# A change to a kernel

A Trainium2 kernel in raw Bass. Each change is traced through the code before it is run; then its result is given, and at the end why.

## The inputs

From the reference program:

~~~python
D_MODEL = 1024
BATCH = 1
SEQ = 256
DEPTH = 2
GRID_W = 64
CTX_LEN = 256
N_MIXERS = 3
EXPAND = 2
E_WIDTH = EXPAND * D_MODEL
HEAD_DIM = 128
N_Q_HEADS = E_WIDTH // HEAD_DIM
N_KV_HEADS = max(1, N_Q_HEADS // 4)
Q_PER_KV = N_Q_HEADS // N_KV_HEADS
KV_WIDTH = N_KV_HEADS * HEAD_DIM
WINDOW = 128
ATTN_BLOCK = 128
ROPE_THETA = 10000.0
S5_GROUP = 16
S5_GROUPS = E_WIDTH // S5_GROUP
S5_STATE = 64
S5_CHUNK = 128
HG_HEAD_DIM = 128
HG_HEADS = E_WIDTH // HG_HEAD_DIM
HG_CHUNK = 64
ATTN_IN = 2 * E_WIDTH + 2 * KV_WIDTH
S5_IN = 2 * E_WIDTH
HG_IN = 5 * E_WIDTH
NORM_EPS = 1e-5
NEG_INF = -1e30
HEAD_DIM_2 = 64
ATT_WIDTH = D_MODEL // 2
ML_WIDTH = D_MODEL // 4
POOL_WIDTH = D_MODEL - ATT_WIDTH - ML_WIDTH
MIX_WIDTH = ATT_WIDTH + ML_WIDTH + POOL_WIDTH
ATT_HEADS = ATT_WIDTH // HEAD_DIM_2
ATT_KV_HEADS = ATT_HEADS // 4
KV_WIDTH_2 = ATT_KV_HEADS * HEAD_DIM_2
ML_HEADS = ML_WIDTH // HEAD_DIM_2
POOL_WINDOWS = (2, 4, 8, 16)
POOL_GROUPS = len(POOL_WINDOWS)
CHUNK = 128
def setup_inputs(seed=0):
    out = dict(first_inputs(seed))
    for name, value in second_inputs(seed + 1).items():
        if name != "x":
            out[name + "_2"] = value
    return out
def setup_inputs(seed=0):
    import zlib
    import numpy as np
    out = dict(_drawn_inputs(seed))
    spreads = {}
    factors = {'ctx': 8.0,
     'c_ctx': 4.889,
     'ada_b': 8.0,
     'attn_w_in': 2.894,
     'attn_sink': 8.0,
     's5_w_in': 4.371,
     's5_lam_re': 64.0,
     's5_lam_im': 64.0,
     's5_log_step': 64.0,
     's5_b_re': 64.0,
     's5_b_im': 64.0,
     's5_c_re': 64.0,
     's5_c_im': 64.0,
     's5_d': 4.801,
     's5_glu_w': 8.0,
     's5_glu_b': 8.0,
     'norm_mix_2': 3.134,
     'q_norm_2': 8.0,
     'k_norm_2': 8.0,
     'ml_norm_2': 8.0,
     'pool_scale_2': 2.8,
     'norm_ffn_2': 2.759}
    for name, (base, spread) in spreads.items():
        noise = np.random.default_rng([zlib.crc32(name.encode()), seed]).standard_normal(out[name].shape)
        drawn = base * np.exp(spread * noise) if base else spread * noise
        out[name] = jnp.asarray(drawn.astype(out[name].dtype))
    for name, factor in factors.items():
        out[name] = (out[name] * factor).astype(out[name].dtype)
    return out
~~~

## The kernel

This version passes the check below. Parts that the changes do not touch are left out, as marked.

~~~python
import math
from contextlib import ExitStack
import concourse.bass as bass
from concourse import mybir
F32 = mybir.dt.float32
F32R = mybir.dt.float32r
ALU = mybir.AluOpType
ACT = mybir.ActivationFunctionType
AX_X = mybir.AxisListType.X
MUL, ADD, SUB, MAX, MIN = ALU.mult, ALU.add, ALU.subtract, ALU.max, ALU.min
D = 1024
# ... lines 12 to 17 stand in the diff
    def count(self, by, keys):
        self.n += by
        for k in keys:
            self.at[k] = self.n
    def counted(self):
        self.plan, self.at, self.n = self.at, {}, 0
class Op:
    def __init__(self, eng, inst, by):
        self.eng, self.inst, self.by = eng, inst, by
# ... lines 27 to 33 left out
class Eng:
    def __init__(self, name, e, marks):
        self.name, self.e, self.met, self.own, self.marks = name, e, {}, None, marks
# ... lines 37 to 40 left out
    def wait_ge(self, sig, key):
        if self.e is not None:
            self._ge(sig, sig.plan[key])
    def wait_own(self):
        if self.e is not None:
            self._ge(*self.own)
    def mark(self, name):
        self.marks[name, self.name] = self.own
    def wait_mark(self, name):
        if self.e is not None:
            for other in ("pe", "act", "dve", "pool"):
                if self.marks["plan"][name, other] is not None:
                    self._ge(*self.marks["plan"][name, other])
# ... lines 54 to 58 left out
    def tt(self, out, a, b, op):
        return self.op(lambda e: e.tensor_tensor(out, a, b, op))
    def ts(self, out, a, s1, s2, op0, op1=None):
        if s2 is None:
            return self.op(lambda e: e.tensor_scalar(out, a, s1, None, op0))
        return self.op(lambda e: e.tensor_scalar(out, a, s1, s2, op0, op1))
# ... lines 65 to 76 left out
    def act(self, out, a, func, bias=0.0, scale=1.0, accum=None):
        if accum is None:
            return self.op(lambda e: e.activation(out, a, func, bias=bias, scale=scale))
        return self.op(lambda e: e.activation(out, a, func, bias=bias, scale=scale, accum_out=accum))
# ... lines 81 to 86 left out
class Ring:
    def __init__(self, aps):
        self.aps, self.plan, self.of = aps, None, {}
        self.reset()
# ... lines 91 to 96 left out
        while self.i in self.held:
# ... lines 98 to 113 left out
def step(gen, n=1):
    for _ in range(n):
        next(gen, None)
def rest(gen):
    for _ in gen:
        pass
# ... lines 120 to 122 left out
def build(nc, I, out):
    ctx = ExitStack()
    with ctx:
        def sb(name, n):
            return ctx.enter_context(nc.sbuf_tensor(name, [128, n], F32))
        signals, rings, marks = [], [], {"plan": None}
        def sig(name):
            signals.append(Signal(ctx.enter_context(nc.semaphore(name))))
            return signals[-1]
        def ring(aps):
            rings.append(Ring(aps))
            return rings[-1]
        mm_done = sig("mm_done")
        tr_done = sig("tr_done")
        act_evac = sig("act_evac")
        act_hi = sig("act_hi")
        act_exp = sig("act_exp")
        act_step = sig("act_step")
        dve_evac = sig("dve_evac")
        dve_lo = sig("dve_lo")
        dve_norm = sig("dve_norm")
        dve_step = sig("dve_step")
        pool_step = sig("pool_step")
# ... lines 146 to 150 left out
        PS = ring([b[:, :] for b in banks])
        XF = sb("X", 8 * 512)[:, :]
        X = XF.rearrange("p (k t) -> p k t", k=8)
# ... lines 154 to 159 left out
        mods = sb("MOD", 288)
        MODS = [mods[:, 2 * a:2 * a + 2 * n].rearrange("p (c s) -> p c s", s=2)
# ... lines 162 to 167 left out
        A = sb("A", AN)
# ... lines 169 to 171 left out
        def RA(a, b):
            if (a, b) not in rounded:
                rounded[a, b] = nc.alloc_sbuf_tensor_at(f"R{a}_{b}", [128, b - a], F32R, offset=a_at + 4 * a)[:, :]
            return rounded[a, b]
# ... lines 176 to 187 left out
        def load_panel(sp, key, w, k0, nk, c0, nco, *until):
            s = WR_.take(sp, key, *until)
            sp.dma(s[:, 0:nk * nco].rearrange("p (k c) -> p k c", k=nk),
                   w[k0 * 128:(k0 + nk) * 128, c0:c0 + nco].rearrange("(k p) c -> p k c", p=128)
                   ).then_inc(landed_w[WR_.of[key]], key)
# ... lines 193 to 196 left out
        class Lin:
            def __init__(self, name, w, K, c0, M, rhs, n, ready, freed, act=None, dve=None):
                self.name, self.w, self.K, self.c0, self.M, self.rhs, self.n = name, w, K, c0, M, rhs, n
                self.ready, self.freed, self.act_, self.dve_ = ready, freed, act, dve
                self.tiles = [(c, min(256, M - c), m) for c in range(0, M, 256) for m in range(0, min(256, M - c), 128)]
# ... lines 202 to 217 left out
            def act(self, act):
                for c, nco, m in self.tiles:
                    if self.act_:
                        act.wait_ge(mm_done, (self.name, c + m))
                        self.act_(act, (c + m) // 128, PS[self.name, c + m])
                    yield
            def dve(self, dve):
                for c, nco, m in self.tiles:
                    if self.dve_:
                        dve.wait_ge(mm_done, (self.name, c + m))
                        self.dve_(dve, (c + m) // 128, PS[self.name, c + m])
                    yield
            def pool(self, pool):
                for _ in self.tiles:
                    yield
        class Tile:
            def __init__(self, key, w, K, c, n, hi, lo, ready, freed, act=None, dve=None, after=None):
# ... lines 235 to 242 stand in the diff
                    for k0 in range(0, t.K, kk):
                        for k1 in range(0, kk, gk):
                            width = 256 if kk == 8 else 128
                            self.grs.append((t, k0, kk, k1, min(gk, kk - k1), (t.key[0], k0, t.c // width * width), width))
                self.end = {g[5]: (g[0].key, g[1] + g[3]) for g in self.grs}
            def groups(self, t):
                return [g for g in self.grs if g[0] is t]
            def more(self, t, g):
# ... lines 251 to 263 stand in the diff
                    yield
            def halves(self, g):
                t, k0, kk, k1, nk, pk, width = g
                co = t.c - pk[2]
                raw = panel(pk, kk, width)[:, k1:k1 + nk, co:co + 128]
                gh, gl = self.GR[t.key, k0 + k1]
                return [raw] + [x[:, 0:nk * 128].rearrange("p (k c) -> p k c", k=nk) for x in (gh, gl)]
            def act_hi(self, act, g):
                key = (g[0].key, g[1] + g[3])
                self.GR.take(act, key, (mm_done, key))
                raw, wh, wl = self.halves(g)
                act.wait_ge(*landed(g[5]))
                act.act(wh, raw, ACT.Copy).then_inc(act_hi, key)
            def make_lo(self, e, g, s):
                key = (g[0].key, g[1] + g[3])
                raw, wh, wl = self.halves(g)
                e.wait_ge(act_hi, key)
                e.tt(wl, raw, wh, SUB).then_inc(s, key)
            def act(self, act):
                ahead = iter(self.grs)
# ... lines 284 to 289 stand in the diff
                        while n < min(i + 2, len(self.grs)):
                            self.act_hi(act, next(ahead))
                            n += 1
# ... lines 293 to 299 left out
                    if j == len(self.tiles) - 1 and t.after:
                        t.after.act(act)
                    yield
# ... lines 303 to 308 stand in the diff
                        while n < min(i + 2, len(self.grs)):
                            self.make_lo(e, next(ahead), s)
                            n += 1
# ... lines 312 to 314 left out
            def lo_pieces(self, lows, t):
                for g in self.groups(t):
                    if lows:
                        next(lows)
                    if self.more(t, g):
                        yield
                    elif not self.fine:
# ... lines 322 to 327 stand in the diff
                        dve.wait_ge(mm_done, t.key)
                        t.dve(dve, PS[t.key])
                    if j and self.tiles[j - 1].after:
                        self.tiles[j - 1].after.dve(dve)
                    if j == len(self.tiles) - 1 and t.after:
                        t.after.dve(dve)
# ... lines 334 to 339 stand in the diff
                        self.tiles[j - 1].after.pool(pool)
                    if j == len(self.tiles) - 1 and t.after:
                        t.after.pool(pool)
# ... lines 343 to 348 stand in the diff
                        _, k0, kk, k1, nk, pk, width = g
                        key = (t.key, k0 + k1)
                        raw, wh, wl = self.halves(g)
                        pe.wait_ge(act_hi, key)
                        for k in range(nk):
                            kx = k0 + k1 + k
                            for sg, rk in t.ready(kx):
                                pe.wait_ge(sg, rk)
                            pe.mm(p, wh[:, k, :], t.hi(kx), kx == 0, False)
                            pe.mm(p, wh[:, k, :], t.lo(kx), False, False)
# ... lines 359 to 373 left out
        class LinTm:
            def __init__(self, name, w, c0, M, tiles, dst, Hs, ready):
                self.name, self.w, self.c0, self.M, self.tiles, self.dst, self.Hs, self.ready = \
                    name, w, c0, M, tiles, dst, Hs, ready
# ... lines 378 to 389 left out
            def act(self, act):
                for tt in self.tiles:
                    act.wait_ge(mm_done, (self.name, tt))
                    act.act(self.dst(tt), PS[self.name, tt][:, 0:self.M], ACT.Copy).then_inc(act_evac, (self.name, tt))
# ... lines 394 to 402 left out
        class Load:
# ... lines 404 to 416 left out
            def dve(self, dve):
# ... lines 418 to 420 left out
                for at in (40, 64, 136, 160, 184, 208):
                    dve.wait_ge(dve_step, "VT")
                    dve.ts(VT[:, at:at + 8], VT[:, at:at + 8], 1.0, None, ADD).then_inc(dve_step, "VT+1")
            def act(self, act):
                act.wait_ge(pool_step, "V0")
# ... lines 426 to 432 left out
                act.wait_ge(pool_step, "CS0")
# ... lines 434 to 436 left out
            def pool(self, pool):
                pool.memset(V[:, :, :], 0.0).then_inc(pool_step, "V0")
                pool.memset(CS[:, :], 0.0).then_inc(pool_step, "CS0")
# ... lines 440 to 442 left out
            def dve(self, dve):
                dve_turn_in(dve, "x", 4)
        def pe_turn_in(pe, name, src, n, ready):
            for tt in range(n):
                pe.wait_ge(*ready(tt))
                for k0 in (0, 4):
# ... lines 449 to 451 left out
                    x.then_inc(tr_done, (name, tt, k0))
        def dve_turn_in(dve, name, n):
            for tt in range(n):
                for k0 in (0, 4):
                    dve.wait_ge(tr_done, (name, tt, k0))
                    dve.copy(X[:, k0:k0 + 4, tt * 128:tt * 128 + 128],
                             PS[name, tt, k0].rearrange("p (k t) -> p k t", k=4)).then_inc(dve_evac, (name, tt, k0), (name, "in"))
        class Ada:
            def __init__(self, name, w, nch, c0, bias, M, flush=()):
                self.name, self.w, self.nch, self.c0, self.bias, self.M = name, w, nch, c0, bias, M
                self.n = nch // 2
                self.flush = (*flush, self.n - 1)
# ... lines 464 to 469 left out
            def pe(self, pe):
                pe.wait_ge(act_step, "CS")
                for i in range(self.n):
                    p = PS.take(pe, (self.name, i), (act_evac, (self.name, i)))
                    v = panel((self.name, i), 8, 256)
                    pe.wait_ge(*landed((self.name, i)))
                    for k in range(8):
# ... lines 477 to 482 stand in the diff
                        pe.wait_ge(act_evac, (self.name, j))
                        r = MROW[self.name, j]
# ... lines 485 to 488 left out
            def act(self, act):
                for i in range(self.n):
                    r = MROW.take(act, (self.name, i), (mm_done, (self.name, "t", i)))
                    act.wait_ge(mm_done, (self.name, i))
                    act.act(r, PS[self.name, i][:, 0:256], ACT.Copy).then_inc(act_evac, (self.name, i))
                    for j in self.turns(i):
# ... lines 495 to 497 left out
                        for m in range(2):
                            x = act.act(self.M[:, 2 * j + m, :], PS[key][:, 2 * m:2 * m + 2], ACT.Identity,
                                        bias=self.bias[:, 2 * j + m:2 * j + m + 1])
                            x.then_inc(act_evac, key, (self.name, "M"))
# ... lines 502 to 506 left out
        ADA = [Ada(f"ada{l}", I["ada_w"][l], 24, 0, VT[:, 32 + 24 * l:56 + 24 * l], MODS[l], (7,))
# ... lines 508 to 510 left out
        def rsqrt_dve(dve, dst, p, n, eps, key):
            dve.ts(dst, p, 1.0 / n, eps, MUL, ADD).then_inc(dve_evac, key)
            dve.wait_ge(act_step, key)
            dve.recip(dst, dst).then_inc(dve_step, key)
        def rsqrt_act(act, dst, key):
            act.wait_ge(dve_evac, key)
            act.act(dst, dst, ACT.Sqrt).then_inc(act_step, key)
        def sumsq_pe(pe, name, c0, SQ):
            p = PS.take(pe, (name, "ss"), (dve_evac, (name, "rs")))
            for k in range(8):
                pe.wait_ge(act_step, (name, "sq", k))
                pe.mm(p[:, c0:512], ones, SQ[:, k % 2, c0:512], k == 0, k == 7).then_inc(mm_done, (name, "ss", k))
        def sumsq_act(act, name, c0, SQ, ready):
            for k in range(8):
                act.wait_ge(*ready(k))
                if k > 1:
                    act.wait_ge(mm_done, (name, "ss", k - 2))
                act.act(SQ[:, k % 2, c0:512], X[:, k, c0:512], ACT.Square).then_inc(act_step, (name, "sq", k))
        SQG, ACC, DG, RT = H[:, 0:2, :], H[:, 2, :], H[:, 3, :], SM[:, 48:52]
        class Gather:
            def __init__(self, name, tiles, m, c0, squares):
                self.name, self.tiles, self.m, self.c0, self.squares = name, tiles, m, c0, squares
# ... lines 533 to 540 left out
            def dve(self, dve):
                m, c0 = self.m, self.c0
                if 1 <= m <= 5:
# ... lines 544 to 552 left out
                    dve.tt(ACC[:, c0:512], first[:, c0:512], x[:, c0:512], ADD).then_inc(dve_step, (self.name, "acc", m))
# ... lines 554 to 564 left out
        def gathered_dve(dve, name, c0, eps):
# ... lines 566 to 575 left out
        def spread_pe(pe, name, c0, last):
            p = PS.take(pe, (name, "rb"), last)
            pe.wait_ge(dve_step, (name, "dg"))
            pe.mm(p[:, c0:512], ones, DG[:, 0:512 - c0], True, True).then_inc(mm_done, (name, "rb"))
        class LayerNorm:
            def __init__(self, name, c0, g, bcol, SQ, RS, tiles):
                self.name, self.c0, self.g, self.bcol, self.SQ, self.RS, self.tiles = name, c0, g, bcol, SQ, RS, tiles
# ... lines 583 to 593 left out
            def act(self, act):
                yield
                sumsq_act(act, self.name, self.c0, self.SQ, lambda k: (dve_step, (self.name, "d", k)))
                rsqrt_act(act, self.RS[:, self.c0:512], (self.name, "rs"))
                yield
# ... lines 599 to 614 left out
        def dve_residual(dve, name, m, p, c0, MOD, gate, ready):
            for s in range(c0 // 256, 2):
                sl = slice(s * 256, s * 256 + 256)
# ... lines 618 to 622 left out
        class Item:
            def __init__(self, q, k, n, scale, sink, mask, ready, v, o, opens, close_act=None, close_dve=None):
                self.q, self.k, self.n, self.scale, self.sink, self.mask, self.ready = q, k, n, scale, sink, mask, ready
                self.v, self.o, self.opens, self.close_act, self.close_dve = v, o, opens, close_act, close_dve
        class Attention:
            def __init__(self, name, items, PB, PTB, SMX, closed):
# ... lines 629 to 729 left out
            def __init__(self, name, raw, table, perm, RO, ready, tab, cos="pool"):
                self.name, self.raw, self.table, self.perm, self.RO, self.ready, self.tab, self.cos = \
                    name, raw, table, perm, RO, ready, tab, cos
# ... lines 733 to 754 left out
            def act(self, act):
                pass
        def act_halves(act, name, hi, raw, n, ready, c0=0):
            for k in range(n):
                for s, key in ready(k):
                    act.wait_ge(s, key)
                act.act(hi[:, k, c0:], raw[:, k, c0:], ACT.Copy).then_inc(act_hi, (name, k))
        def dve_halves(dve, name, hi, lo, raw, n, c0=0):
            for k in range(n):
                dve.wait_ge(act_hi, (name, k))
                dve.tt(lo[:, k, c0:], raw[:, k, c0:], hi[:, k, c0:], SUB).then_inc(dve_lo, (name, k))
# ... lines 766 to 828 left out
        tiles = [tile1("k1", 0, m, 2048, k1_act(m), after=rope1("k1", 0, m, KT[:, m, 256:512])) for m in range(4)]
# ... lines 830 to 851 left out
            def act(self, act):
                act.wait_ge(SS.l_pt, "p")
            def dve(self, dve):
                dve.wait_ge(SS.l_pt, "p")
        AT1 = [attention1(g) for g in range(4)]
        for at in AT1:
# ... lines 858 to 860 left out
        def out_tile(name, w, K, m, hi, lo, n, c0, M, gate, ready, tx, norm, squares=True):
# ... lines 862 to 868 left out
            def act(self, act):
                act.wait_mark("at1")
                act_halves(act, "oo", OOH, OO, 16, lambda k: [])
            def dve(self, dve):
                dve.wait_ge(act_evac, ("ada0", "M"))
                dve_halves(dve, "oo", OOH, OOL, OO, 16)
# ... lines 875 to 892 left out
        SS = S5(nc, I, dict(locals()))
# ... lines 894 to 916 left out
            def act(self, act):
                act.wait_mark("s5")
                act_halves(act, "g", GH, G, 16, lambda k: [(act_step, ("gelu", k // 4, 1))])
            def dve(self, dve):
                dve.wait_mark("s5")
                dve_halves(dve, "g", GH, GL, G, 16)
# ... lines 923 to 936 left out
            def dve(self, dve):
                dve.wait_mark("ctx2")
                dve_turn_in(dve, "c2", 2)
# ... lines 940 to 953 left out
            def act(self, act):
                rsqrt_act(act, RT[:, 0:2], ("fin", "rs"))
# ... lines 956 to 1084 left out
        (self.mm_done, self.tr_done, self.act_evac, self.act_step, self.dve_evac, self.dve_step, self.pool_step) = [
            L[k] for k in ("mm_done", "tr_done", "act_evac", "act_step", "dve_evac", "dve_step", "pool_step")]
# ... lines 1087 to 1336 left out
        for key in self.panels(q):
# ... lines 1338 to 1474 left out
    def __init__(self, s5):
        self.s5 = s5
# ... lines 1477 to 1501 left out
        def tt(o, a, b, op, key=None):
            dve.wait_own()
            dve.tt(o, a, b, op).then_inc(s.dve_step, key)
        def ts(o, a, s1, s2, op0, op1=None, key=None):
            dve.wait_own()
            dve.ts(o, a, s1, s2, op0, op1).then_inc(s.dve_step, key)
# ... lines 1508 to 1557 left out
        ts(xr, xr, 1.0, None, ADD, key="abar")
        yield
class Setup2:
    def __init__(self, s5):
        self.s5 = s5
# ... lines 1563 to 1577 left out
        def tt(o, a, b, op):
            dve.wait_own()
            dve.tt(o, a, b, op).then_inc(s.dve_step)
# ... lines 1581 to 1627 left out
        for _ in range(9):
# ... lines 1629 to 1638 left out
        for _ in range(11):
# ... lines 1640 to 1650 left out
class Tables:
    def __init__(self, s5, A):
        s = self.s = s5
        XF = s.XF
# ... lines 1655 to 1772 left out
    def pool(self, pool):
        s = self.s
        yield
        for t in range(18):
            yield
            if t < 16:
                for h in range(2):
# ... lines 1780 to 1798 left out
                    pool.tt(TI, cv(1), pw(0), MUL).then_inc(s.pool_step)
                    pool.wait_for(x)
                    pool.tt(U1, cv(0), pw(1), MUL).then_inc(s.pool_step)
                    pool.wait_own()
                    pool.tt(TI, TI, U1, SUB).then_inc(s.pool_step, ("T", u))
            yield
class TablesDone:
    def __init__(self, s5):
        self.s = s5
# ... lines 1808 to 1811 left out
    def dve(self, dve):
        s = self.s
        dve.wait_ge(s.mm_done, ("K", 31))
        dve.wait_ge(s.l_ct[0], 30)
        dve.wait_ge(s.l_ct[1], 31)
        dve.wait_ge(s.l_kf, 15)
class Layer:
    def __init__(self, nc, I, L, l):
# ... lines 1820 to 1824 left out
        (mm_done, tr_done, act_evac, act_hi, act_exp, act_step, dve_evac, dve_lo, dve_norm, dve_step, pool_step) = [
            L[k] for k in ("mm_done", "tr_done", "act_evac", "act_hi", "act_exp", "act_step", "dve_evac", "dve_lo",
                           "dve_norm", "dve_step", "pool_step")]
# ... lines 1828 to 1830 left out
        c0, MOD, N = 256 * l, MODS[2 + l], f"b{l}"
# ... lines 1832 to 1841 left out
        SQ, RS = take3(2), take(512)
# ... lines 1843 to 1849 left out
        PB, PTB = ring([pb[0:2], pb[2:4], HP[0:2]]), ring([ptb, HP[2:4]])
        EB, WB = ring([eb[0:2], [eb[2], HP[4]]]), ring([wb, HP[5:7]])
        SMX = ring([take(8) for _ in range(4)])
# ... lines 1853 to 1857 left out
        RO, ROP = ring([take(512) for _ in range(5)]), ring([take(512) for _ in range(2)])
        S1 = take(16).rearrange("p (k s) -> p k s", s=2)
# ... lines 1860 to 1868 left out
        class Consts:
            def pool(self, pool):
                pool.wait_mark(N)
                pool.dma(ROPE2, I["rope2"]).then_inc(l_rope, "r")
                pool.dma(BAND, I["band"]).then_inc(l_band, "b")
                pool.dma(MT2, I["tri"]).then_inc(l_tri, "t")
                pool.dma(SEL[0:4, :], I["sel"]).then_inc(l_sel, "s")
# ... lines 1876 to 1940 stand in the diff
            def act(self, act):
                c, key = self.c, (self.name, "hq")
                rb = RO.take(act, key, (dve_step, (self.name, "hn")))
                act.wait_ge(*self.ready)
                act.act(rb[:, c:512], self.raw, ACT.Square).then_inc(act_step, key)
                rsqrt_act(act, rb[:, c:512], (self.name, "hr"))
# ... lines 1947 to 1951 left out
            def dve(self, dve):
                c, key = self.c, (self.name, "hq")
                rb = RO[key]
# ... lines 1955 to 1958 left out
                dve.stt(self.dst, self.raw, self.vcol, rb[:, c:512], MUL, MUL).then_inc(dve_step, (self.name, "hn"))
# ... lines 1960 to 1964 left out
        class Keys:
# ... lines 1966 to 1981 left out
            def act(self, act):
                for m in range(2):
                    act.wait_ge(mm_done, (N, "k", m))
                    act.act(KD[:, m, :], PS[N, "k", m], ACT.Copy).then_inc(act_evac, (N, "k", m))
# ... lines 1986 to 1992 left out
        class Gates:
# ... lines 1994 to 2006 left out
            def act(self, act):
                act.wait_ge(mm_done, (N, "g16"))
                act.act(G16, PS[N, "g16"][0:16, :], ACT.Copy).then_inc(act_evac, (N, "g16"))
                for d in range(2):
# ... lines 2011 to 2016 left out
                    act.act(tmp4, tmp4, ACT.Exp, scale=-1.0).then_inc(act_step)
# ... lines 2018 to 2060 left out
            def dve(self, dve):
                for d in range(2):
                    dve.wait_ge(tr_done, (N, "ac", d))
                    dve.copy(ACOL[:, d * 16:d * 16 + 16], PS[N, "ac", d][:, 0:16]).then_inc(dve_evac, (N, "ac", d))
# ... lines 2065 to 2170 left out
            def __init__(self, a):
                self.a = a
# ... lines 2173 to 2184 left out
            def act(self, act):
                key = (N, "pm", self.a)
                act.wait_ge(mm_done, key)
                act.act(PTP[:, self.a, c0:512], PS[key][:, c0:512], ACT.Copy).then_inc(act_evac, key)
        class PoolOut:
            def __init__(self, a):
                self.a = a
# ... lines 2192 to 2200 left out
            def dve(self, dve):
                a, key = self.a, (N, "po", self.a)
                dve.wait_ge(mm_done, key)
                dve.ts(MX[:, 6 + a, c0:512], PS[key][:, c0:512], vec(2, 24 + 2 * l + a), None, MUL
                       ).then_inc(dve_evac, key, (N, "mx", 6 + a))
# ... lines 2206 to 2220 left out
        class Mlstm:
# ... lines 2222 to 2235 left out
            def pe(self, pe):
                for n in range(NW + 2):
# ... lines 2238 to 2266 left out
                    if n < NW:
                        u, first, last, j, lo, hi = work[n]
# ... lines 2269 to 2272 left out
                    if n >= 2:
                        u, first, last, j, lo, hi = work[n - 2]
# ... lines 2275 to 2284 left out
            def act(self, act):
                for n in range(NW + 2):
                    if n == 0:
                        self.stab_act(act, 0)
                    if n < NW:
                        u, first, last, j, lo, hi = work[n]
# ... lines 2291 to 2301 left out
                    if n >= 2:
                        u, first, last, j, lo, hi = work[n - 2]
                        a, d = units[u]
                        if last:
                            key = (N, "em", a, d)
                            rb = RO.take(act, key, (dve_evac, (N, "num", a, d)) if d == 0 else (dve_step, (N, "hm", a, d)))
# ... lines 2308 to 2314 left out
            def pool(self, pool):
                for n in range(NW + 2):
                    if n < NW:
                        u, first, last, j, lo, hi = work[n]
# ... lines 2319 to 2326 left out
            def dve(self, dve):
                for n in range(NW + 2):
                    if n < NW:
                        u, first, last, j, lo, hi = work[n]
# ... lines 2331 to 2338 left out
                    if 1 <= n <= NW:
                        u, first, last, j, lo, hi = work[n - 1]
# ... lines 2341 to 2343 left out
                        if lo <= 128 * j < hi:
                            dve.wait_ge(pool_step, (N, "tri", n - 1))
# ... lines 2346 to 2350 left out
                    if n >= 2:
                        u, first, last, j, lo, hi = work[n - 2]
# ... lines 2353 to 2356 left out
            def close_sum(self, dve, a, d, n):
                rb, rc = RO[N, "em", a, d], RO[N, "den", a, d]
# ... lines 2359 to 2361 left out
                dve.tt(rb[:, c0:512], rc[:, c0:512], rb[:, c0:512], MAX).then_inc(dve_step, (N, "max", a, d))
                dve.wait_own()
                dve.recip(rb[:, c0:512], rb[:, c0:512]).then_inc(dve_step)
# ... lines 2365 to 2369 left out
                else:
                    dve.tt(rb[:, c0:512], pn[:, c0:512], rb[:, c0:512], MUL).then_inc(dve_evac, (N, "num", a, d))
                    dve.wait_own()
                    dve.tt(HM[:, a, c0:512], HM[:, a, c0:512], rb[:, c0:512], ADD).then_inc(dve_step, (N, "hm", a, d))
# ... lines 2374 to 2386 left out
        class LastHead:
            def __init__(self, a):
                self.a = a
            def pe(self, pe):
                hm_norm[self.a].pe(pe)
            def act(self, act):
                hm_norm[self.a].act(act)
            def dve(self, dve):
                mlstm.close_head(dve, self.a)
        MXH, MXL = [RV(a, 4096, 8) for a in (16384, 20480)]
        GRX = ring([(RA(a, a + 1024), RA(a + 1024, a + 2048)) for a in (24576, 26624, 28672)])
        class HalvesMX:
            def act(self, act):
                act.wait_mark(N + "mix")
                act_halves(act, N + "mx", MXH, MX, 8, lambda k: [], c0)
            def dve(self, dve):
                dve.wait_ge(act_evac, (f"ada{2 + l}", "t", 11))
                dve_halves(dve, N + "mx", MXH, MXL, MX, 8, c0)
        outp = Lin3([out_tile(N + "out", I["w_out_2"][l], 8, m, MXH[:, :, c0:512], MXL[:, :, c0:512], nc0, c0, MOD, 16,
# ... lines 2406 to 2421 stand in the diff
                act.act(s[:, 0:nc0], p, ACT.Silu).then_inc(act_evac, (N + "fg", m))
            return f
        def up_act(m):
            def f(act, p):
                act.wait_ge(dve_evac, (N + "fu", m))
                act.act(AFH[:, m, 0:nc0], SGB[N, "ff", m][:, 0:nc0], ACT.Copy).then_inc(act_hi, (N, "af", m))
            return f
        def up_dve(m):
            def f(dve, p):
                s = SGB[N, "ff", m][:, 0:nc0]
                dve.wait_ge(act_evac, (N + "fg", m))
                dve.tt(s, p, s, MUL).then_inc(dve_evac, (N + "fu", m))
                dve.wait_ge(act_hi, (N, "af", m))
                dve.tt(AFL[:, m, 0:nc0], s, AFH[:, m, 0:nc0], SUB).then_inc(dve_lo, (N, "af", m))
            return f
        def hk(k):
            return HHf[:, k, c0:512]
# ... lines 2439 to 2445 stand in the diff
                              act=lambda act, p, m=m: gate_act(m)(act, p[:, 0:nc0])))
            tiles.append(Tile((N + "fu", m), I["w_ffn_up_2"][l], 8, 128 * m, nc0, hk, lk, ht_ready, dve_evac,
# ... lines 2448 to 2463 stand in the diff
            on(kn[1])
            on(vm)
            on(kr[0])
# ... lines 2467 to 2470 left out
            for m in range(4):
                step(gq)
# ... lines 2473 to 2476 left out
            rest(on(lqm))
# ... lines 2478 to 2480 left out
            rest(on(lkm))
            on(qr[3])
            rest(on(lmo))
            steps = on(mlstm)
# ... lines 2485 to 2491 stand in the diff
                    else:
                        step(steps)
                    yield
            fill = filler()
            for i, _ in enumerate(on(attn)):
                step(fill, 2 if l or i % 3 == 2 else 1)
            rest(fill)
            on(LastHead(1))
            step(backlog, 2)
            e.mark(N + "mix")
            on(HalvesMX())
# ... lines 2503 to 2518 stand in the diff
    import numpy as np
    f = np.float32
    i = np.arange(128)
# ... lines 2522 to 2558 left out
    for g, w in enumerate((2, 4, 8, 16)):
        for t in range(256):
            lo, hi = max(t - w // 2, 0), min(t + w // 2, 256)
# ... lines 2562 to 2571 left out
def kernel(**inputs):
# ... lines 2573 to 2584 left out
    aps = {n: nc.dram_tensor("in_" + n, a.shape, _mybir.dt.from_np(a.dtype), kind="ExternalInput").ap()
# ... lines 2586 to 2590 left out
~~~

## The check

Each version is built for the chip and then run in the instruction-level simulator with its race detector on. The run must end, and the outputs must be finite and agree with the reference within bounds. A version can fail by a data race, a semaphore race, a deadlock, NaN or inf, wrong values, a read of memory that it has not written, or a refusal by the build. The simulator fills memory that was never written with NaN and refuses most reads of bytes that still belong to an earlier tile.

## Change 1, to the kernel above

~~~diff
--- before.py
+++ after.py
@@ -12,6 +12,7 @@
 ALPHA = 4.0 ** 0.25
 SLOT = 2048
 NSLOT = 4
+LOG=[]
 class Signal:
     def __init__(self, sem):
         self.sem, self.n, self.at, self.plan = sem, 0, {}, None
@@ -235,8 +236,9 @@
                 self.key, self.w, self.K, self.c, self.n, self.hi, self.lo = key, w, K, c, n, hi, lo
                 self.ready, self.freed, self.act, self.dve, self.after = ready, freed, act, dve, after
         class Lin3:
-            def __init__(self, tiles, GR, gk=8, sub="dve", start=None, lead=0, fine=False):
+            def __init__(self, tiles, GR, gk=8, sub="dve", start=None, lead=0, fine=False, prime=False):
                 self.tiles, self.GR, self.sub, self.start, self.lead, self.fine = tiles, GR, sub, start, lead, fine
+                self.prime = prime
                 self.grs = []
                 for t in tiles:
                     kk = 11 if t.K == 22 else t.K
@@ -251,13 +253,20 @@
                 return self.fine and g is not self.groups(t)[-1]
             def sp(self, sp):
                 done = set()
+                def load(g):
+                    t, k0, kk, k1, nk, pk, width = g
+                    if pk not in done:
+                        done.add(pk)
+                        s = pool_step if self.sub == "pool" else dve_lo
+                        load_panel(sp, pk, t.w, k0, kk, pk[2], width, (s, self.end[pk]))
+                if self.prime:
+                    for g in self.grs[0:2]:
+                        load(g)
+                    yield
                 for j, t0 in enumerate(self.tiles):
                     for t in self.tiles[j:j + 1 + self.lead]:
-                        for _, k0, kk, k1, nk, pk, width in self.groups(t):
-                            if pk not in done:
-                                done.add(pk)
-                                s = pool_step if self.sub == "pool" else dve_lo
-                                load_panel(sp, pk, t.w, k0, kk, pk[2], width, (s, self.end[pk]))
+                        for g in self.groups(t):
+                            load(g)
                     for g in self.groups(t0):
                         if self.more(t0, g):
                             yield
@@ -284,6 +293,10 @@
                 n = i = 0
                 if self.start:
                     act.wait_mark(self.start)
+                if self.prime:
+                    for n in (1, 2):
+                        self.act_hi(act, next(ahead))
+                    yield
                 for j, t in enumerate(self.tiles):
                     for g in self.groups(t):
                         i += 1
@@ -303,6 +316,10 @@
             def lows(self, e, s):
                 ahead = iter(self.grs)
                 n = i = 0
+                if self.prime:
+                    self.make_lo(e, next(ahead), s)
+                    n = 1
+                    yield
                 for t in self.tiles:
                     for g in self.groups(t):
                         i += 1
@@ -322,6 +339,9 @@
                         return
             def dve(self, dve):
                 lows = self.lows(dve, dve_lo) if self.sub == "dve" else None
+                if self.prime:
+                    next(lows)
+                    yield
                 for j, t in enumerate(self.tiles):
                     yield from self.lo_pieces(lows, t)
                     if t.dve:
@@ -334,6 +354,8 @@
                     yield
             def pool(self, pool):
                 lows = self.lows(pool, pool_step) if self.sub == "pool" else None
+                if self.prime:
+                    yield
                 for j, t in enumerate(self.tiles):
                     yield from self.lo_pieces(lows, t)
                     if j and self.tiles[j - 1].after:
@@ -343,6 +365,8 @@
                     yield
             def pe(self, pe):
                 s = pool_step if self.sub == "pool" else dve_lo
+                if self.prime:
+                    yield
                 for j, t in enumerate(self.tiles):
                     p = PS.take(pe, t.key, (t.freed, t.key), hold=self.fine)[:, 0:t.n]
                     for g in self.groups(t):
@@ -477,6 +501,12 @@
                         j = 32 * (k % 4)
                         x = pe.mm(p[j:j + 32, 0:256], CS[:, self.c0 + 2 * k:self.c0 + 2 * k + 32], v[:, k, :], k < 4, k >= 4)
                     x.then_inc(mm_done, (self.name, i))
+                    if pe.e is None:
+                        import sys
+                        f = sys._getframe(1); st=[]
+                        while f is not None and len(st)<8:
+                            st.append((f.f_code.co_name, f.f_lineno)); f=f.f_back
+                        LOG.append((self.name, i, [x for x in st if x[0] in ('flow','filler')]))
                     for j in self.turns(i):
                         key = (self.name, "t", j)
                         p = PS.take(pe, key, (act_evac, key))
@@ -1876,65 +1906,84 @@
                 pool.dma(PW, I["pool_w_2"][l].rearrange("(a b) i o -> (b i) a o", b=2)).then_inc(l_pw, "w")
                 pool.memset(sc4[4][0:4, :], 0.0).then_inc(pool_step, (N, "zero"))
         class RmsMod:
-            def __init__(self, name, cc, nv, cs, csh, ready, Hd, mod):
+            def __init__(self, name, cc, nv, cs, csh, ready, Hd, mod, halves=None):
                 self.name, self.cc, self.nv, self.cs, self.csh, self.ready, self.Hd = name, cc, nv, cs, csh, ready, Hd
-                self.mod = mod
+                self.mod, self.halves = mod, halves
             def pe(self, pe):
                 if self.ready:
                     sumsq_pe(pe, self.name, self.cc, SQ)
                 else:
                     gathered_pe(pe, self.name, self.cc)
-            def pe2(self, pe):
-                if not self.ready:
-                    spread_pe(pe, self.name, self.cc, (dve_step, (self.name, 7)))
             def act(self, act):
-                if not self.ready:
+                if self.ready:
+                    def ready(k):
+                        for s, key in self.ready(k)[:-1]:
+                            act.wait_ge(s, key)
+                        return self.ready(k)[-1]
+                    sumsq_act(act, self.name, self.cc, SQ, ready)
+                    rsqrt_act(act, RS[:, self.cc:512], (self.name, "rs"))
+                else:
                     rsqrt_act(act, RT[:, 0:4 - self.cc // 128], (self.name, "rs"))
-                    return
-                def ready(k):
-                    for s, key in self.ready(k)[:-1]:
-                        act.wait_ge(s, key)
-                    return self.ready(k)[-1]
-                sumsq_act(act, self.name, self.cc, SQ, ready)
-            def act2(self, act):
-                if self.ready:
-                    rsqrt_act(act, RS[:, self.cc:512], (self.name, "rs"))
             def dve(self, dve):
-                if not self.ready:
-                    gathered_dve(dve, self.name, self.cc, 1e-6)
-            def dve2(self, dve):
                 cc, name = self.cc, self.name
-                rs = RS
                 if self.ready:
                     dve.wait_ge(mm_done, (name, "ss", 7))
                     rsqrt_dve(dve, RS[:, cc:512], PS[name, "ss"][:, cc:512], D, 1e-6, (name, "rs"))
                 else:
-                    rs = PS[name, "rb"]
+                    gathered_dve(dve, name, cc, 1e-6)
+            def pe2(self, pe):
+                if not self.ready:
+                    spread_pe(pe, self.name, self.cc, (dve_step, (self.name, "n", 7)))
+                yield
+            def act2(self, act):
+                cc, name = self.cc, self.name
+                act.wait_ge(act_evac, self.mod)
+                act.wait_ge(dve_step, (name, "s1"))
+                for k in range(9):
+                    if k < 8:
+                        act.wait_ge(dve_step, (name, "n", k))
+                        for s in range(cc // 256, 2):
+                            sl = slice(s * 256, s * 256 + 256)
+                            act.act(self.Hd[:, k, sl], self.Hd[:, k, sl], ACT.Identity, scale=S1[:, k, s:s + 1],
+                                    bias=MOD[:, self.csh + k, s:s + 1]).then_inc(act_step, (name, k))
+                    if k and self.halves:
+                        hname, hi, lo = self.halves
+                        act.wait_ge(act_step, (name, k - 1))
+                        act.act(hi[:, k - 1, cc:512], self.Hd[:, k - 1, cc:512], ACT.Copy).then_inc(act_hi, (hname, k - 1))
+                    yield
+            def dve2(self, dve):
+                cc, name = self.cc, self.name
                 dve.wait_ge(act_evac, self.mod)
                 for s in range(2):
-                    dve.tt(S1[:, :, s], MOD[:, self.cs:self.cs + 8, s], self.nv, MUL).then_inc(dve_step)
-                dve.wait_own()
-                if not self.ready:
+                    dve.tt(S1[:, :, s], MOD[:, self.cs:self.cs + 8, s], self.nv, MUL).then_inc(dve_step, (name, "s1"))
+                rs = RS
+                if self.ready:
+                    dve.wait_ge(dve_step, (name, "rs"))
+                else:
+                    rs = PS[name, "rb"]
                     dve.wait_ge(mm_done, (name, "rb"))
-                for k in range(8):
-                    dve.tt(self.Hd[:, k, cc:512], X[:, k, cc:512], rs[:, cc:512], MUL).then_inc(dve_step)
-                    dve.wait_own()
-                    for s in range(cc // 256, 2):
-                        sl = slice(s * 256, s * 256 + 256)
-                        dve.ts(self.Hd[:, k, sl], self.Hd[:, k, sl], S1[:, k, s:s + 1], MOD[:, self.csh + k, s:s + 1],
-                               MUL, ADD).then_inc(dve_step, (name, k))
+                for k in range(11 if self.halves else 8):
+                    if k < 8:
+                        dve.tt(self.Hd[:, k, cc:512], X[:, k, cc:512], rs[:, cc:512], MUL).then_inc(dve_step, (name, "n", k))
+                    if k > 2 and self.halves:
+                        hname, hi, lo = self.halves
+                        dve.wait_ge(act_hi, (hname, k - 3))
+                        dve.wait_ge(act_step, (name, k - 3))
+                        dve.tt(lo[:, k - 3, cc:512], self.Hd[:, k - 3, cc:512], hi[:, k - 3, cc:512], SUB
+                               ).then_inc(dve_lo, (hname, k - 3))
+                    yield
         def second_half(st):
             class Second:
                 def pe(self, pe):
-                    st.pe2(pe)
+                    yield from st.pe2(pe)
                 def act(self, act):
-                    st.act2(act)
+                    yield from st.act2(act)
                 def dve(self, dve):
-                    st.dve2(dve)
+                    yield from st.dve2(dve)
             return Second()
         rm1 = RmsMod(N + "m1", 0, VT[:, 224 + 8 * l:232 + 8 * l], 8, 0, x_ready, H, (f"ada{2 + l}", "t", 7))
         def h_ready(k):
-            return [(dve_step, (N + "m1", k))]
+            return [(act_step, (N + "m1", k))]
         class HeadNorm:
             def __init__(self, name, dst, raw, c, vcol, ready):
                 self.name, self.dst, self.raw, self.c, self.vcol, self.ready = name, dst, raw, c, vcol, ready
@@ -2406,16 +2455,11 @@
                               lambda k: [(dve_lo, (N + "mx", k))], None, N + "m2") for m in range(8)], GRX)
         AFH, AFL = [RV(i * 11264, 11264, 22) for i in range(2)]
         HLf, HHf = RV(22528, 4096, 8), HR.rearrange("p (k t) -> p k t", k=8)
-        GRF = ring([(RA(26624 + 2048 * i, 27648 + 2048 * i), RA(27648 + 2048 * i, 28672 + 2048 * i)) for i in range(3)])
+        GRF = ring([(RA(26624 + 2048 * i, 27648 + 2048 * i), RA(27648 + 2048 * i, 28672 + 2048 * i)) for i in (2, 1, 0)])
         SGB = ring([A[:, 32768 + 512 * i:33280 + 512 * i] for i in range(2)])
         HT = AV(4096, 4096, 8)
         rm2 = RmsMod(N + "m2", c0, VT[:, 240 + 8 * l:248 + 8 * l], 32, 24, None, HT,
-                     (f"ada{2 + l}", "M"))
-        class HalvesHT:
-            def act(self, act):
-                act_halves(act, N + "ht", HHf, HT, 8, lambda k: [(dve_step, (N + "m2", k))], c0)
-            def dve(self, dve):
-                dve_halves(dve, N + "ht", HHf, HLf, HT, 8, c0)
+                     (f"ada{2 + l}", "M"), (N + "ht", HHf, HLf))
         def gate_act(m):
             def f(act, p):
                 s = SGB.take(act, (N, "ff", m), (dve_lo, (N, "af", m)))
@@ -2439,7 +2483,7 @@
         def lk(k):
             return HLf[:, k, c0:512]
         def ht_ready(k):
-            return [(dve_lo, (N + "ht", 7))]
+            return [(dve_lo, (N + "ht", k))]
         tiles = []
         for m in range(22):
             tiles.append(Tile((N + "fg", m), I["w_ffn_gate_2"][l], 8, 128 * m, nc0, hk, lk, ht_ready, act_evac,
@@ -2448,16 +2492,20 @@
                               act=up_act(m), dve=lambda dve, p, m=m: up_dve(m)(dve, p[:, 0:nc0])))
         tiles += [out_tile(f"fd{l}", I["w_ffn_down_2"][l], 22, m, AFH[:, :, 0:nc0], AFL[:, :, 0:nc0], nc0, c0, MOD, 40,
                            lambda k: [(dve_lo, (N, "af", k))], None, "fin" if l else "b1m1") for m in range(8)]
-        ffn = Lin3(tiles, GRF)
+        ffn = Lin3(tiles, GRF, prime=True)
+        def weave(second, backlog, at):
+            for k in range(8):
+                step(second)
+                if k in at:
+                    step(backlog)
+            rest(second)
         def flow(e, on, backlog):
             e.mark(N)
             on(Consts())
             if e.name in ("act", "dve"):
                 e.wait_mark(N)
             on(rm1)
-            step(backlog, l)
-            on(second_half(rm1))
-            step(backlog, 3 - l)
+            weave(on(second_half(rm1)), backlog, (0, 1, 2) if l == 0 else (1, 3))
             on(Keys())
             on(va)
             on(kn[0])
@@ -2485,7 +2533,7 @@
             def filler():
                 parts = [PoolMean(0), PoolMean(1), PoolOut(0), PoolOut(1)]
                 for i in range(4 + NW + 2):
-                    if i % (3 if l == 0 else 4) == 0:
+                    if i % 5 in (0, 2) if l == 0 else i % 4 == 0:
                         step(backlog)
                     if i < 4:
                         on(parts[i])
@@ -2503,16 +2551,12 @@
             rest(on(outp))
             e.mark(N + "ff")
             on(rm2)
-            step(backlog)
-            on(second_half(rm2))
-            if l:
-                rest(backlog)
-            else:
-                step(backlog, 3)
             if e.name in ("act", "dve"):
                 e.wait_mark(N + "ff")
-            on(HalvesHT())
-            rest(on(ffn))
+            ff = on(ffn)
+            step(ff)
+            weave(on(second_half(rm2)), backlog, (1, 3))
+            rest(ff)
         self.flow = flow
 CONST_SPEC = [("ident", 128), ("ones", 128), ("blk", 128), ("perm1", 128), ("perm2", 128), ("pick", 2), ("dmask", 2), ("eye16", 16)]
 def constants():
~~~

### Trace

1. Hunks in order.
   - `LOG=[]` is a plain Python list.
   - `Lin3` gains `prime`. Its `sp` loads panels through `load(g)`, and every engine method gets a first yielded piece.
   - `Ada.pe` appends to `LOG` when `pe.e is None`.
   - `RmsMod`: scale and shift move from DVE to ACT in `act2`, with keys `(name,"s1")`, `(name,"n",k)` on dve_step and `(name,k)` on act_step. The fp32r halves are folded in through `halves`.
   - `h_ready` waits on act_step.
   - `GRF` slot order becomes (2, 1, 0), and `HalvesHT` is removed.
   - `ht_ready(k)` waits on key k instead of key 7.
   - `weave` interleaves backlog steps, the backlog counts change, and `ffn` is primed before `second_half(rm2)`.

2. The `LOG` code emits no instruction. `x.then_inc(mm_done, (self.name, i))` has already run, and the `x` in the list comprehension is local to it. Nothing on the chip changes.

3. `Lin3.sp` with `prime`. In `ffn`, `grs[0]` is fg tile 0 and `grs[1]` is fu tile 0 (K=8, gk=8, one group each). Their panels A and B are loaded, then it yields. In the main loop `done` skips both. fg tile 1 shares panel A (width 256), so nothing is loaded twice.

4. `Lin3.act`: `for n in (1, 2)` leaves n=2 after two `act_hi`. On the first trip of the main loop i=1, so `while n < min(i + 2, ...)` issues the third. `lows` makes one, sets n=1 and yields; its first trip makes the second and third. The third waits on the third `act_hi`, which ACT issues after the weave without needing DVE's later work. Counts agree with the unprimed schedule. On DVE the `next(lows)` of the prime consumes the prime yield, and `lo_pieces` continues one per tile.

5. Memory of the primed slots. Slot order (2, 1, 0) gives columns 30720..32768, then 28672..30720, then 26624..28672. `GRX` used 24576..30720, so the second primed slot coincides with its last slot. Is `outp` finished with it? `e.mark(N + "ff")` follows `rest(on(outp))`, and ACT and DVE run `e.wait_mark(N + "ff")` before `step(ff)`; `wait_mark` covers pe, act, dve and pool. Those old readers are ordered.

6. `HHf` is a view of `HR`, used alongside H, and H holds `SQG`, `ACC` and `DG` of the gathered norm. Can ACT write `hi[:, 3]` while PE still reads `DG`? `spread_pe` reads `DG` and increments mm_done `(name,"rb")`. DVE waits for that before `(name,"n",0)`, ACT waits for `"n",0` before scaling, and the halves come after. The chain closes it.

7. RAW on ACT itself: `Hd[:, k-1]` is written by Identity and read by Copy on the same engine. The Trainium skill warns that queue order alone does not make a same-engine read after write safe: a ScalarE accumulator output was read stale. Here `act.wait_ge(act_step, (name, k - 1))` stands between. With two increments per k when cc=0, the key keeps the later count. For k=8 only the copy of 7 is issued.

8. DVE trips, halves present: k=0,1,2 only multiply. At k=3 it multiplies, waits act_hi 0 and act_step 0, and writes `lo[:, 0]`. The last trip, k=10, makes lo 7. ACT's hi 0 comes at its trip 1 and needs only `"n",0` and `"n",1`, both issued before DVE's k=3. No circular wait.

9. `S1` is now read by ACT as `scale`. `act.wait_ge(dve_step, (name, "s1"))` holds the count of the second of the two writes. In the ready path, `rs = RS` waits `(dve_step, (name,"rs"))`, put by `rsqrt_dve` on the reciprocal. The removed `wait_own` after the `S1` writes is replaced by these; the one in the loop, by ACT's wait on `(name, "n", k)`.

10. PSUM: `spread_pe` now frees the bank on `(dve_step, (self.name, "n", 7))`, the last read of `PS[name,"rb"]`. Scale and shift touch SBUF only.

11. `ht_ready(k)` per k: could `AFH` (0..11264) overwrite `HT` (4096..8192) while `HT` is read? `AFH` is written only after a finished up tile, whose matmuls covered k=7 and so waited dve_lo 7. All `HT` reads precede. `HLf` at 22528..26624 overlaps older MXL and GRX bytes, finished by the mark in step 5.

12. `S1` comes from `take(16)`, and its address is left out. During the weave the new writers beside it are slots 2 and 1 and `HLf`; slot 0 is written by ACT only after its last `S1` read. Whether `S1` lies under `HLf` or the primed slots is not printed, so no fault follows.

13. Does ACT wait on its own future? `act2` waits `(ada..., "t", 7)` in rm1 and `(ada..., "M")` in rm2 at its first trip, before any backlog step of that weave.
    - l=0: the three early steps now come after the rm1 wait, where the old text also had `step(backlog, 0)` before it.
    - The old rm2 had one step before the wait; the filler changes from i%3==0 to i%5 in (0,2). If `work` had 16 entries for l=0 (range 22), that would be 8 against 9 steps, which would make up the removed one: 14 before the wait in both; the entries are not printed, so this count stays open.
    - l=1: two early steps instead of three, the pre-wait step is gone, and b0 ends with two instead of three. By the wait fewer steps have run, and `rest(backlog)` is gone.

    The backlog's length and panels per step are left out, so a missing step cannot be shown.

14. Weight slots: panels A and B sit in two of four slots during the weave. A panel frees only at `self.end[pk]`, tile 1's lo, which comes after the weave. Two backlog steps of one panel each fill the other two slots and do not wait on A. More panels per step would make SP wait for A while ACT waits for that ada. The step size is not printed, but (1, 3) fits exactly four slots.

15. `weave` steps `on(second_half(..))` on sp and pool too, where no method exists. Existing code already steps `on(mlstm)`, though the body of `on` is not printed. PE's `pe2` yields once and is then exhausted; `step` uses `next(gen, None)`.

16. Weighing. Every printed new access is closed by a named wait. The riskiest is the early write of the primed GRF slots, closed by `e.wait_mark(N + "ff")`. What stays open is the ada schedule for l=1 and the address of `S1`; a fault there would be a deadlock first, then a race. The matched counts and the reversed slot order fit a working version, so a pass is expected.

Verdict before the run: it passes the check (chance of passing: 70 in 100).

### Result

The version deadlocked.

~~~text
DeadlockException: Deadlock detected!
simulate(): machine quiescent with 19 timeline(s) still parked — deadlock:
  Core 0: ACT waits for an instruction of its own.
  Core 0: ACT is stuck at I-4762 (EventSemaphore, just before kernel.py:80): act_evac (Sem102) is 655 and must be >= 661. ACT I-4769 (Activation, kernel.py:80) would add 1, but comes 4 instructions after this wait, on the same engine; 27 more instructions would add to it.
  Core 0: SP is stuck at I-1019 (DMACopy, kernel.py:87): dve_lo (Sem107) is 331 and must be >= 341. DVE I-9853
~~~

## Trying a fix

Step 13 asked the right question and left it open. ACT stands at 655 on act_evac and waits for 661, which only ACT can supply. Of the 28 increments behind the wait, 22 fit the `(N + "fg", m)` tiles, and six fit Ada pieces; so this is most likely b1. The wait is `act.wait_ge(act_evac, self.mod)` in `act2`, with key "M". Before, DVE waited there while ACT ran on through `rest(backlog)`; now `weave` issues the awaited pieces after the wait. SP's 341 is a consequence: 331, eight `lo` halves, fu 0 and fg 1 free the first primed panel. The DVE entry is cut. The repair must put b1's remaining Ada pieces before the wait, and before the primed panels hold two slots.

~~~diff
--- before.py
+++ after.py
@@ -2552,9 +2552,11 @@
             e.mark(N + "ff")
             on(rm2)
+            if l:
+                rest(backlog)
             if e.name in ("act", "dve"):
                 e.wait_mark(N + "ff")
             ff = on(ffn)
             step(ff)
-            weave(on(second_half(rm2)), backlog, (1, 3))
+            weave(on(second_half(rm2)), backlog, () if l else (1, 3))
             rest(ff)
         self.flow = flow
~~~

In b1 every Ada piece is now issued before ACT's wait, so "M" names only earlier increments, and any piece that two steps would have missed runs too. Its panels come before `step(ff)` and need no primed slot. Layer b0 keeps its weave, whose wait ACT evidently passed. The primed `ffn` and the halves stay. What remains is a race or wrong value in the unrun end of b1, for instance at the unprinted address of `S1`; b0 ran the same code, so a pass is likely. Chance of passing: 83 in 100.

The patched version passed the check.

The run confirms the cure; the patched version was not run on a chip. Both edits act for `l` alone, so the wait that deadlocked was in b1, which the try had only inferred. The body of `turns` and the list of the backlog's pieces are left out, so the six increments are matched to Ada pieces by their number and by the patch, not by printed lines. "The repair must put b1's remaining Ada pieces before the wait" is too strong: `act2` reads columns 24 to 31 and, through `S1`, which `dve2` makes, columns 32 to 39; turn 19 completes these, so a wait on that turn would need only the turns up to it in front. The patch gives up the backlog's overlap with b1's second weave. In b0 the "M" wait still depends on step counts.

## Why change 1 failed

The rule comes from the code and the message: an in-order queue cannot pass a wait that only its own later instructions satisfy. `count` overwrites `self.at[k]`, so a shared key names its last increment. Before the change another engine held the wait, so ACT stayed free to issue those increments.

A chip would likely hang too (not run): the Trainium skill calls ScalarE's queue strict FIFO and lists unsatisfiable waits as a hang cause.

The trace in hindsight. Step 13 asked the right question, "Does ACT wait on its own future?", and noted that `act2` waits "before any backlog step of that weave". For l=0 it then counted "14 before the wait in both". That comparison assumed that the old wait blocked ACT. It stood in `dve2`, on DVE, so ACT was free to issue the later steps. Even equal counts would therefore have proved nothing. For l=1, the layer at fault, step 13 saw that "fewer steps have run" before the wait and that `rest(backlog)` was gone, but set this aside with "a missing step cannot be shown" and did not ask which engine had held the old wait.

The printed `count`, the shared key in `then_inc(act_evac, key, (self.name, "M"))` and `weave(..., (1, 3))` show that any turn of that Ada left in the weave lies behind the wait.

Step 8's "No circular wait" followed only ACT against DVE inside the trips and omitted the opening wait. Step 14's "fits exactly four slots" rested on an assumed one panel per step; the patched version keeps `(1, 3)` for l=0 and completes, but tests no such step in b1's second weave. Step 16 let neat counts outweigh the place that it had marked as open.

To carry over. When a wait moves to another engine, or the work that it awaits moves in the program, check whether the waiting engine itself makes the awaited increments, and whether the key names the last of several increments, some of them issued after the wait.
